# A change to a kernel

A Trainium2 kernel in Tile. Each change is traced through the code before it is run; then its result is given, and at the end why.

## The reference

~~~python
import jax, jax.numpy as jnp
from jax import lax
import numpy as np
D_MODEL = 1024
BATCH = 1
SEQ = 2048
DEPTH = 1
N_MIXERS = 2
MLSTM_HEADS = 4
MLSTM_DK = 128
MLSTM_DV = D_MODEL // MLSTM_HEADS
MLSTM_CHUNK = 128
QK_WIDTH = MLSTM_HEADS * MLSTM_DK
V_WIDTH = MLSTM_HEADS * MLSTM_DV
N_GATE_COLS = 4 * MLSTM_HEADS
MLSTM_IN_WIDTH = 2 * QK_WIDTH + 2 * V_WIDTH + N_GATE_COLS
FORGET_BIAS = 3.0
POOL_WINDOWS = (2, 4, 8, 16)
POOL_GROUPS = len(POOL_WINDOWS)
POOL_GROUP_WIDTH = D_MODEL // POOL_GROUPS
D_FF = 4 * D_MODEL
PLE_DIM = 256
N_MLSTM_LAYERS = (DEPTH + N_MIXERS - 1) // N_MIXERS
N_POOL_LAYERS = DEPTH // N_MIXERS
EPS = 1e-6
kernel_name = 'hybrid_mlstm_pool_encoder'
def rmsnorm(x, gain):
    x32 = x.astype(jnp.float32)
    y = x32 * lax.rsqrt(jnp.mean(jnp.square(x32), axis=-1, keepdims=True) + EPS)
    return (y * gain.astype(jnp.float32)).astype(x.dtype)
def mlstm_scan(q, k, v, i_pre, f_pre):
    B, H, S, DK = q.shape
    DV = v.shape[-1]
    L = MLSTM_CHUNK
    NC = S // L
    def chunks(t):
        return jnp.moveaxis(t.reshape((B, H, NC, L) + t.shape[3:]), 2, 0)
    qc, kc, vc = chunks(q), chunks(k), chunks(v)
    ic = chunks(i_pre)
    bc = jnp.cumsum(chunks(jax.nn.log_sigmoid(f_pre)), axis=-1)
    lower = jnp.tril(jnp.ones((L, L), dtype=bool))
    def step(carry, xs):
        C, n, m = carry
        q_, k_, v_, i_, b_ = xs
        b_last = b_[..., -1]
        log_d = jnp.where(lower, b_[..., :, None] - b_[..., None, :] + i_[..., None, :], -jnp.inf)
        log_inter = b_ + m[..., None]
        m_t = jnp.maximum(log_inter, jnp.max(log_d, axis=-1))
        d = jnp.exp(log_d - m_t[..., None])
        inter = jnp.exp(log_inter - m_t)
        s = jnp.einsum('bhtd,bhsd->bhts', q_, k_) * d
        num = jnp.einsum('bhts,bhsv->bhtv', s, v_) + inter[..., None] * jnp.einsum('bhtd,bhvd->bhtv', q_, C)
        den = jnp.sum(s, axis=-1) + inter * jnp.einsum('bhtd,bhd->bht', q_, n)
        h = num / jnp.maximum(jnp.abs(den), jnp.exp(-m_t))[..., None]
        log_w = b_last[..., None] - b_ + i_
        m_new = jnp.maximum(b_last + m, jnp.max(log_w, axis=-1))
        w = jnp.exp(log_w - m_new[..., None])
        decay = jnp.exp(b_last + m - m_new)
        C = decay[..., None, None] * C + jnp.einsum('bhsv,bhsd->bhvd', w[..., None] * v_, k_)
        n = decay[..., None] * n + jnp.einsum('bhs,bhsd->bhd', w, k_)
        return (C, n, m_new), h
    init = (jnp.zeros((B, H, DV, DK), jnp.float32),
            jnp.zeros((B, H, DK), jnp.float32),
            jnp.zeros((B, H), jnp.float32))
    _, hs = lax.scan(step, init, (qc, kc, vc, ic, bc))
    return jnp.moveaxis(hs, 0, 2).reshape(B, H, S, DV)
def mlstm_mixer(xn, w_in, b_gates, head_norm, w_out):
    B, S, _ = xn.shape
    u = xn @ w_in
    q, k, v, o, g = jnp.split(u, [QK_WIDTH, 2 * QK_WIDTH, 2 * QK_WIDTH + V_WIDTH,
                                  2 * QK_WIDTH + 2 * V_WIDTH], axis=-1)
    q = q.reshape(B, S, MLSTM_HEADS, MLSTM_DK).transpose(0, 2, 1, 3).astype(jnp.float32)
    k = (k.reshape(B, S, MLSTM_HEADS, MLSTM_DK).transpose(0, 2, 1, 3).astype(jnp.float32)
         * (MLSTM_DK ** -0.5))
    v = v.reshape(B, S, MLSTM_HEADS, MLSTM_DV).transpose(0, 2, 1, 3).astype(jnp.float32)
    g = g.reshape(B, S, 4, MLSTM_HEADS).astype(jnp.float32) + b_gates.astype(jnp.float32)
    g = g.transpose(2, 0, 3, 1)
    h_fwd = mlstm_scan(q, k, v, g[0], g[1])
    flip = lambda t: jnp.flip(t, axis=2)
    h_bwd = flip(mlstm_scan(flip(q), flip(k), flip(v), flip(g[2]), flip(g[3])))
    h = (h_fwd + h_bwd).transpose(0, 2, 1, 3)
    h = h * lax.rsqrt(jnp.mean(jnp.square(h), axis=-1, keepdims=True) + EPS)
    h = h * head_norm.astype(jnp.float32).reshape(MLSTM_HEADS, MLSTM_DV)
    h = h.reshape(B, S, V_WIDTH) * jax.nn.sigmoid(o.astype(jnp.float32))
    return h.astype(xn.dtype) @ w_out
def pool_mixer(xn, w_in, w_grp, scale, w_out):
    B, S, D = xn.shape
    u = (xn @ w_in).astype(jnp.float32)
    cs = jnp.concatenate([jnp.zeros((B, 1, D), jnp.float32), jnp.cumsum(u, axis=1)], axis=1)
    t = jnp.arange(S)
    pooled = []
    for gi, win in enumerate(POOL_WINDOWS):
        c0, c1 = gi * POOL_GROUP_WIDTH, (gi + 1) * POOL_GROUP_WIDTH
        lo = jnp.clip(t - win // 2, 0, S)
        hi = jnp.clip(t + win - win // 2, 0, S)
        csg = cs[:, :, c0:c1]
        mean = (csg[:, hi] - csg[:, lo]) / (hi - lo).astype(jnp.float32)[None, :, None]
        pooled.append(mean)
    y = jnp.concatenate(pooled, axis=-1) - u
    y = jnp.einsum('bsgc,gcd->bsgd', y.reshape(B, S, POOL_GROUPS, POOL_GROUP_WIDTH),
                   w_grp.astype(jnp.float32)).reshape(B, S, D)
    y = y * scale.astype(jnp.float32)
    return y.astype(xn.dtype) @ w_out
def sqrelu_mlp(xn, w1, w2):
    return jnp.square(jax.nn.relu(xn @ w1)) @ w2
def setup_inputs(seed: int = 0) -> dict:
    key = jax.random.key(seed)
    ks = jax.random.split(key, 24)
    def nrm(k, shape, fan_in):
        return jax.random.normal(k, shape, jnp.float32) * (fan_in ** -0.5)
    def gain(k, shape):
        return 1.0 + 0.05 * jax.random.normal(k, shape, jnp.float32)
    nA, nB = N_MLSTM_LAYERS, N_POOL_LAYERS
    gate_base = jnp.array([0.0, FORGET_BIAS, 0.0, FORGET_BIAS], jnp.float32)[None, :, None]
    return {
        'x': jax.random.normal(ks[0], (BATCH, SEQ, D_MODEL), jnp.float32),
        'p': jax.random.normal(ks[1], (DEPTH, BATCH, SEQ, PLE_DIM), jnp.float32),
        'norm_mix': gain(ks[2], (DEPTH, D_MODEL)),
        'norm_mlp': gain(ks[3], (DEPTH, D_MODEL)),
        'norm_ple': gain(ks[4], (DEPTH, D_MODEL)),
        'norm_final': gain(ks[5], (D_MODEL,)),
        'mlstm_w_in': nrm(ks[6], (nA, D_MODEL, MLSTM_IN_WIDTH), D_MODEL),
        'mlstm_b_gates': gate_base + 0.1 * jax.random.normal(ks[7], (nA, 4, MLSTM_HEADS), jnp.float32),
        'mlstm_head_norm': gain(ks[8], (nA, V_WIDTH)),
        'mlstm_w_out': nrm(ks[9], (nA, V_WIDTH, D_MODEL), V_WIDTH),
        'pool_w_in': nrm(ks[10], (nB, D_MODEL, D_MODEL), D_MODEL),
        'pool_w_grp': nrm(ks[11], (nB, POOL_GROUPS, POOL_GROUP_WIDTH, POOL_GROUP_WIDTH), POOL_GROUP_WIDTH),
        'pool_scale': gain(ks[12], (nB, D_MODEL)),
        'pool_w_out': nrm(ks[13], (nB, D_MODEL, D_MODEL), D_MODEL),
        'mlp_w1': nrm(ks[14], (DEPTH, D_MODEL, D_FF), D_MODEL),
        'mlp_w2': nrm(ks[15], (DEPTH, D_FF, D_MODEL), D_FF),
        'ple_w': nrm(ks[16], (DEPTH, PLE_DIM, D_MODEL), PLE_DIM),
        'ple_gate_w': nrm(ks[17], (DEPTH, D_MODEL, D_MODEL), D_MODEL),
        'ple_gate_b': 0.02 * jax.random.normal(ks[18], (DEPTH, D_MODEL), jnp.float32),
    }
def reference(x, p, norm_mix, norm_mlp, norm_ple, norm_final,
              mlstm_w_in, mlstm_b_gates, mlstm_head_norm, mlstm_w_out,
              pool_w_in, pool_w_grp, pool_scale, pool_w_out,
              mlp_w1, mlp_w2, ple_w, ple_gate_w, ple_gate_b):
    h = x
    for i in range(DEPTH):
        xn = rmsnorm(h, norm_mix[i])
        j = i // N_MIXERS
        if i % N_MIXERS == 0:
            mix = mlstm_mixer(xn, mlstm_w_in[j], mlstm_b_gates[j], mlstm_head_norm[j], mlstm_w_out[j])
        else:
            mix = pool_mixer(xn, pool_w_in[j], pool_w_grp[j], pool_scale[j], pool_w_out[j])
        h = h + mix
        h = h + sqrelu_mlp(rmsnorm(h, norm_mlp[i]), mlp_w1[i], mlp_w2[i])
        gate = jax.nn.sigmoid((rmsnorm(h, norm_ple[i]) @ ple_gate_w[i] + ple_gate_b[i]).astype(jnp.float32))
        h = h + (gate * (p[i] @ ple_w[i]).astype(jnp.float32)).astype(h.dtype)
    return rmsnorm(h, norm_final)
_drawn_inputs = setup_inputs
def setup_inputs(seed=0):
    import zlib
    import numpy as np
    out = dict(_drawn_inputs(seed))
    spreads = {}
    factors = {'norm_ple': 23.113, 'ple_gate_b': 57.812}
    for name, (base, spread) in spreads.items():
        noise = np.random.default_rng([zlib.crc32(name.encode()), seed]).standard_normal(out[name].shape)
        drawn = base * np.exp(spread * noise) if base else spread * noise
        out[name] = __import__('jax').numpy.asarray(drawn.astype(out[name].dtype))
    for name, factor in factors.items():
        out[name] = (out[name] * factor).astype(out[name].dtype)
    return out
~~~

## The kernel

This version passes the check below. Parts that the changes do not touch are left out, as marked.

~~~python
from contextlib import ExitStack
import concourse.bass as bass
import concourse.tile as tile
from concourse import mybir
from concourse.masks import make_identity
from concourse._compat import with_exitstack
F32 = mybir.dt.float32
F32R = mybir.dt.float32r
AF = mybir.ActivationFunctionType
ALU = mybir.AluOpType
AX = mybir.AxisListType
PSUM = bass.MemoryType.PSUM
DRAM = bass.MemoryType.DRAM
P = 128
S = 2048
D = 1024
KD = D // P
NC = S // P
H = 4
DK = 128
DV = 256
DVE = DV + 1
DVX = DV + 2
# ... lines 24 to 30 stand in the diff
def hybrid_mlstm_kernel(
    ctx: ExitStack,
    tc: tile.TileContext,
    x: bass.AP,
    p: bass.AP,
    norm_mix: bass.AP,
    norm_mlp: bass.AP,
    norm_ple: bass.AP,
    norm_final: bass.AP,
    w_in: bass.AP,
    b_gates: bass.AP,
    head_norm: bass.AP,
    w_out: bass.AP,
    w1: bass.AP,
    w2: bass.AP,
    ple_w: bass.AP,
    gate_w: bass.AP,
    gate_b: bass.AP,
    out: bass.AP,
):
    nc = tc.nc
    x, p, out = x[0], p[0, 0], out[0]
    w_in, w_out, w1, w2, ple_w, gate_w = (w[0] for w in (w_in, w_out, w1, w2, ple_w, gate_w))
    const = ctx.enter_context(tc.tile_pool(name="const", bufs=1))
    dram = ctx.enter_context(tc.tile_pool(name="dram", bufs=1, space=DRAM))
    psm = ctx.enter_context(tc.tile_pool(name="psm", bufs=1, space=PSUM))
    sb = ctx.enter_context(tc.tile_pool(name="sb", bufs=1))
    def ps_mm(name):
        return psm.tile([P, 512], F32, tag="mm", bufs=4, name=name)
    def ps_tr(name):
        return psm.tile([P, 512], F32, tag="tr", bufs=3, name=name)
    def ps_s(name):
        return psm.tile([P, 512], F32, tag="s", bufs=1, name=name)
    def Ht(name, shape, dt=F32):
        return sb.tile(shape, dt, tag="H", bufs=NH, name=name)
    def Ot(name, shape, dt=F32):
        return sb.tile(shape, dt, tag="O", bufs=NO, name=name)
    def St(name, shape, dt=F32):
        return sb.tile(shape, dt, tag="S", bufs=6, name=name)
    class Engine:
        def __init__(self, engine):
            self.engine, self.last, self.strict = engine, None, False
        def __getattr__(self, name):
            f = getattr(self.engine, name)
            def call(*a, **kw):
                if self.strict and self.last is not None:
                    with tc.issue_after(self.last.ins):
                        r = f(*a, **kw)
                else:
                    r = f(*a, **kw)
                self.last = r
                return r
            return call
    def strict(*engines):
        for e in (V, A, TE):
            e.strict = e in engines
    V, A, G, TE, SP = Engine(nc.vector), Engine(nc.scalar), nc.gpsimd, Engine(nc.tensor), nc.sync
    rowc = {}
    table = {"set": None, "last": None}
    def in_order(f):
        if table["last"] is None:
            table["last"] = f()
        else:
            with tc.issue_after(table["last"].ins):
                table["last"] = f()
    def act(o_, i_, func, **kw):
        name = "sigmoid" if func == AF.Sigmoid else "exp_ln"
        if name == "exp_ln" and table["set"] != name:
            in_order(lambda: A.preload_act_table_set("natural_log_exp_and_others"))
        table["set"] = name
        in_order(lambda: A.activation(o_, i_, func, **kw))
    in_order(lambda: A.preload_act_table_set("natural_log_exp_and_others"))
    table["set"] = "exp_ln"
    ident = const.tile([P, P], F32, name="ident")
    make_identity(nc, ident)
    ones = const.tile([P, P], F32, name="ones")
    G.memset(ones, 1.0)
    gains = {nm: const.tile([P, KD], F32, name=f"g_{nm}") for nm in ("mix", "hn", "ple")}
    def gain_load(nm, g):
        SP.dma_start(gains[nm], g.rearrange("(k p) -> p k", p=P))
# ... lines 111 to 113 left out
    v_d = dram.tile([NC, P, D], F32, name="v_d")
    og_d = dram.tile([NC, P, KD, P], F32, name="og_d")
    cb_d = dram.tile([NC, P, 2, H, DVX], F32, name="cb_d")
    h1_d = dram.tile([NC, P, D], F32, name="h1_d")
# ... lines 118 to 171 left out
    def rows_w(w, r0):
        return Weight(w[r0:r0 + P, :], [P, D])
# ... lines 174 to 199 left out
    class Prep:
# ... lines 201 to 206 left out
        def dma(self):
            if self.raw is None:
                self.raw = []
                for j in range(4):
                    t = Ot("raw", [P, D])
                    SP.dma_start(t, self.load(j))
                    self.raw.append(t)
        def square(self, j):
            if j == 0:
                self.ss, self.xs = small("ss"), []
            xs = Ht("xs", [P, D])
# ... lines 218 to 236 left out
        def dma1(self, j):
            self.raw = self.raw or []
            t = Ot("raw", [P, D])
            SP.dma_start(t, self.load(j))
            self.raw.append(t)
        def norm1(self, j):
            ss = small("ss1")
            xs = Ht("xs", [P, D])
# ... lines 245 to 274 left out
    def shuffle(dst, m, srcs, tile_=Ht):
# ... lines 276 to 278 left out
        for q in range(4):
            G.dma_start(dst[8 * m:8 * m + 8, :, q].rearrange("b i e -> i b e"),
# ... lines 281 to 290 left out
    class Early(Prep):
# ... lines 292 to 297 left out
        def norm(self):
            ss = small("sse4")
            junk = Ht("junk", [P, D])
# ... lines 301 to 324 left out
    gcol = const.tile([P, P], F32, name="gcol")
    wcol = const.tile([P, P], F32, name="wcol")
    ecol = const.tile([P, P], F32, name="ecol")
    dcb = const.tile([P, P], F32, name="dcb")
# ... lines 329 to 424 left out
        def __init__(self, left, B_, n, after, prep=None):
# ... lines 426 to 472 left out
    def store(c, dst, src):
        (SP if c >= 8 else G).dma_start(dst, src)
    def k_shuffle(t, h, c0):
        for m in range(2):
# ... lines 477 to 480 left out
            if h == H - 1:
                for a in range(4):
                    (G if c0 >= 8 else SP).dma_start(kt_d[(c0 + 2 * m) * P:(c0 + 2 * m + 2) * P, a].rearrange("(b i) e -> i b e", i=32),
# ... lines 484 to 507 left out
    def v_groups(prs, blk, c0, n, ws, nk):
        gate = c0 + n == D
# ... lines 510 to 568 left out
    def gate_prep():
# ... lines 570 to 623 left out
        G.dma_start(dc_d.unsqueeze(1), dec)
        G.dma_start(dcb, dc_d.partition_broadcast(P))
# ... lines 626 to 630 left out
        for d in range(2):
            prt = slice(64 * d, 64 * d + 64)
            G.dma_start(nm_d[:, d].rearrange("c h t -> h c t"), nM[prt])
        it = z(13)
        act(it, nM, AF.Exp, bias=m0)
        for d in range(2):
            G.dma_start(in_d[:, d].rearrange("c h t -> h c t"), it[64 * d:64 * d + 64])
# ... lines 638 to 659 left out
    def v_load(c):
        t = Ht("vst", [P, D])
        SP.dma_start(t, v_d[c])
        return t.rearrange("p (h v) -> p h v", h=H)
    def v_split(t, eng=None, m=G):
# ... lines 665 to 682 left out
    def bwd_steps(c):
# ... lines 684 to 690 left out
        def two():
# ... lines 692 to 694 left out
            for i in range(2):
                G.dma_start(cb_d[c - 1, :, i], r[i].bitcast(F32))
        return [load, one, two]
    ta_d = dram.tile([4, 2, P, 2, 512], F32, name="ta_d")
    class TokensA(Right1):
# ... lines 700 to 707 left out
        def make(self, m):
# ... lines 709 to 711 left out
            def store(nm):
                G.dma_start(ta_d[int(nm[1]) - 1, m], s[nm])
            def t1():
                new("T1")
                for i in range(2):
                    t, (h2, l2), (h1, l1) = s["T1"][:, i], self.parts("B12", 2 * m + i), self.parts("B11", 2 * m + i)
                    d = St("d", [P, 512])
                    V.tensor_tensor(t, h2.bitcast(F32), h1.bitcast(F32), op=sub_)
                    V.tensor_tensor(d, l2.bitcast(F32), l1.bitcast(F32), op=sub_)
                    V.tensor_tensor(t, t, d, op=add_)
                store("T1")
            def less(nm, a, b):
                def f():
                    new(nm)
                    for i in range(2):
                        t = s[nm][:, i]
                        if a[0] == "T":
                            for n_, x_ in enumerate(self.parts(b, 2 * m + i)):
                                V.tensor_tensor(t, s[a][:, i] if n_ == 0 else t, x_.bitcast(F32), op=sub_)
                        else:
                            h_, l_ = self.parts(a, 2 * m + i)
                            V.tensor_tensor(t, h_.bitcast(F32), s[b][:, i], op=sub_)
                            V.tensor_tensor(t, t, l_.bitcast(F32), op=add_)
                    store(nm)
                return f
            return [t1, less("T2", "B22", "T1"), less("T3", "T2", "B11"), less("T4", "B21", "T2")]
        def zload(self, nm):
            for m in range(2):
                self.z[nm, m] = Ot("z", [P, 2, 512])
                SP.dma_start(self.z[nm, m], ta_d[int(nm[1]) - 1, m])
    def pair_job(B_, blk, col, finish, scale=None):
        e = {}
        def after(i, ps):
            t = St("ev", [P, 512])
            if i in (0, 2, 3, 6):
                if scale is None:
                    A.copy(t, ps)
                else:
                    A.activation(t, ps, AF.Copy, scale=scale)
                if i < 6:
                    e[i] = t
                else:
                    finish(t, 1, 0)
            else:
                t = e.pop({1: 0, 4: 3, 5: 2}[i])
                if scale is None:
                    V.tensor_tensor(t, ps, t, op=add_)
                else:
                    V.scalar_tensor_tensor(t, ps, scale, t, op0=ALU.mult, op1=add_)
                finish(t, *{1: (0, 0), 4: (1, 1), 5: (0, 1)}[i])
        left = LeftW(w_in, col)
        return Job7(left, B_, 4, after)
    def kq_pair(B_, blk, qk, hp):
        yy = {}
        def finish(t, i, l):
            h, c0 = 2 * hp + i, blk * 8 + 4 * l
            t = t.rearrange("p (c t) -> p c t", c=4)
            SP.dma_start(kq_d[c0:c0 + 4, :, qk, h, :].rearrange("c p t -> p c t"), t)
            if qk:
                return
            if l not in yy:
                yy[l] = [Ht("y", [P, 2, 8, 2, 32]), 0]
            y = yy[l][0]
            for m in range(2):
                V.transpose(y[:, m, :, i, :], t[:, 2 * m:2 * m + 2].rearrange("p c (b i) -> p (c b) i", i=32))
            yy[l][1] += 1
            if yy[l][1] == 2:
                for m in range(2):
                    for a in range(4):
                        G.dma_start(kt_d[(c0 + 2 * m) * P:(c0 + 2 * m + 2) * P, a, 64 * hp:64 * hp + 64].rearrange("(b i) e -> i b e", i=32),
                                    y[32 * a:32 * a + 32, m].rearrange("i b h j -> i b (h j)"))
        return pair_job(B_, blk, (QC if qk else KC) + hp * 256, finish, None if qk else DK ** -0.5)
    def o_pair(B_, blk, jp):
        def finish(t, i, l):
            j, c0 = 2 * jp + i, blk * 8 + 4 * l
            act(t, t, AF.Sigmoid)
            V.tensor_scalar_mul(t, t, gains["hn"][:, j:j + 1])
            SP.dma_start(og_d[c0:c0 + 4, :, j, :].rearrange("c p t -> p c t"), t.rearrange("p (c t) -> p c t", c=4))
        return pair_job(B_, blk, OC + jp * 256, finish)
    wo = [rows_w(w_out, k * P) for k in range(KD)]
    class Chunk:
# ... lines 793 to 799 stand in the diff
            SP.dma_start(self.kq, kq_d[c])
            self.mb = Ht("mb", [P, 2, H, P])
            SP.dma_start(self.mb, nm_d[c].partition_broadcast(P))
            self.ib = Ht("ib", [P, 2, H, P])
            SP.dma_start(self.ib, in_d[c].partition_broadcast(P))
        def dma1(self):
# ... lines 806 to 816 stand in the diff
            c = self.c
            self.og = Ot("og", [P, KD, P])
            SP.dma_start(self.og, og_d[c])
            self.xt = Ot("xt", [P, D])
            SP.dma_start(self.xt, x[c * P:(c + 1) * P, :])
        def scores(self):
            self.pS = ps_s("pS")
            for h in range(H):
                TE.matmul(self.pS[:, h * P:(h + 1) * P], self.kq[:, 0, h], self.kq[:, 1, h], start=True, stop=True)
        def pre(self):
            for d in range(2):
                G.tensor_tensor(self.ib[:, d], self.kq[:, 1], self.ib[:, d], op=ALU.mult)
        def exps(self):
            for d in range(2):
                for h in range(H):
# ... lines 832 to 839 stand in the diff
                V.tensor_tensor(self.mb[:, d], self.pS.rearrange("p (h t) -> p h t", h=H), self.mb[:, d], op=ALU.mult)
                A.copy(self.pT[0][:, d], self.mb[:, d])
            for d in range(2):
                V.tensor_tensor(self.pT[1][:, d], self.mb[:, d], self.pT[0][:, d].bitcast(F32), op=ALU.subtract)
            self.nt = [None, None]
        def q_split(self):
            self.qs = [Ht("qsh", [P, 2, H, P], F32R), Ht("qsl", [P, 2, H, P], F32R)]
            split(self.qs[0], self.qs[1], self.ib, G)
        def wk_split(self):
            if self.c < NC - 1:
                self.wk = wk_of(self.kt, 0, self.c)
        def nums(self, d):
            C = Chunk.Cs if d == 0 else self.cb
            self.nt[d] = Ht("nt", [P, H, DVE])
            for h in range(H):
                pn = ps_mm("pn")[:, :DVX]
                mm3(pn, self.pT[0][:, d, h], self.pT[1][:, d, h], self.vx[0][:, h], self.vx[1][:, h], True, C is None)
                if C is not None:
                    mm3(pn, self.qs[0][:, d, h], self.qs[1][:, d, h], C[0][:, h], C[1][:, h], False, True)
                A.copy(self.nt[d][:, h], pn[:, :DVE])
        def state(self):
            if self.c < NC - 1:
                Chunk.Cf = state_update(Chunk.Cf, self.wk, self.vx, 0, self.c)
                Chunk.Cs = [Ht("Chi", [P, H, DVX], F32R), Ht("Clo", [P, H, DVX], F32R)]
                A.copy(Chunk.Cs[0], Chunk.Cf)
        def state_lo(self):
            if self.c < NC - 1:
                V.tensor_tensor(Chunk.Cs[1], Chunk.Cf, Chunk.Cs[0].bitcast(F32), op=ALU.subtract)
        def norm(self):
            c, nt = self.c, self.nt
            rd = small("rd")
            for d in range(2):
                den = nt[d][:, :, DV]
                r = rd[:, d * H:(d + 1) * H]
                V.scalar_tensor_tensor(r, den, -1.0, den, op0=ALU.mult, op1=ALU.max)
                V.tensor_tensor(r, r, cols(ecol, d, c), op=ALU.max)
            V.reciprocal(rd, rd)
            ss = self.ss = self.ss or small("ssh")
            jk = Ht("jk", [P, H, DV])
            for h in range(H):
                a, b = nt[0][:, h, 0:DV], nt[1][:, h, 0:DV]
                A.activation(a, a, AF.Copy, scale=rd[:, h:h + 1])
                V.scalar_tensor_tensor(a, b, rd[:, H + h:H + h + 1], a, op0=ALU.mult, op1=ALU.add)
                A.activation(jk[:, h], a, AF.Square, scale=1.0 / 16.0, accum_out=ss[:, h:h + 1])
            self.hr = jk
        def norm_end(self):
            rh = self.rh = rstd(self.ss[:, :self.nss], self.nss)
            jk, nt = self.hr, self.nt
            for h in range(H):
                A.activation(jk[:, h], nt[0][:, h, 0:DV], AF.Copy, scale=rh[:, h:h + 1])
        def transposes(self):
            hf = self.hr.rearrange("p h v -> p (h v)")
            self.hi = Ht("hThi", [P, KD, P], F32R)
            self.lo = Ht("hTlo", [P, KD, P], F32R)
            for g4 in range(2):
                pt = ps_tr("pth")
                for j in range(4):
                    k = g4 * 4 + j
                    TE.transpose(pt[:, j * P:(j + 1) * P], hf[:, k * P:(k + 1) * P], ident)
                ks = slice(g4 * 4, g4 * 4 + 4)
                V.tensor_tensor(self.og[:, ks], pt.rearrange("p (k t) -> p k t", t=P), self.og[:, ks], op=ALU.mult)
                split(self.hi[:, ks], self.lo[:, ks], self.og[:, ks], V)
        def out(self, n):
            ps = ps_mm("pso")
            sl = slice(n * 512, (n + 1) * 512)
            for k in range(KD):
                mm3(ps, self.hi[:, k], self.lo[:, k], wo[k].hi[:, sl], wo[k].lo[:, sl], k == 0, k == KD - 1)
            V.tensor_tensor(self.xt[:, sl], ps, self.xt[:, sl], op=ALU.add)
            if n == 1:
                SP.dma_start(h1_d[self.c], self.xt)
    hid_d = dram.tile([NQ, P, 2, NF // 2, 256], F32, name="hid_d")
    x0_d = dram.tile([2, KD, P, 512], F32, name="x0_d")
    tz_d = dram.tile([4, 2, P, 2, 512], F32, name="tz_d")
    class Left1(LeftW):
        def __init__(self, f):
            super().__init__(w1, f * 256)
    class Left2(Left):
        def __init__(self, q, p0, n):
            super().__init__(n)
            self.q, self.p0 = q, p0
# ... lines 920 to 966 left out
    class Tokens0(Right1):
        rows = staticmethod(lambda d, t: d[t])
        def steps(self, t):
            s = {}
            def load():
                s["raw"] = Ot("raw", [P, D])
                SP.dma_start(s["raw"], h1_d[t])
            def square(chunk):
                chunk.ss, chunk.nss = small("ssh"), H + 1
                A.activation(Ht("xs", [P, D]), s["raw"], AF.Square, scale=1.0 / 32.0, accum_out=chunk.ss[:, H:H + 1])
            def norm(chunk):
                s["xs"] = Ht("xs", [P, D])
# ... lines 979 to 1009 left out
    class Early_row(Early):
        def norm(self):
            ss = small("sse4")
            junk = Ht("junk", [P, D])
# ... lines 1014 to 1018 left out
    class Tokens1(Right1):
# ... lines 1020 to 1023 left out
        def at(self, nm, m, tile_=Ht):
            return shuffled(self.e[int(nm[2]) - 1].d, 2 * (int(nm[1]) - 1) + m, tile_)
        def sums(self, m):
# ... lines 1027 to 1030 left out
            def t():
                t3 = Ot("z", [P, 2, 512])
                G.tensor_tensor(t3, s["B22"], s["B12"], op=sub_)
                G.tensor_tensor(s["B12"], s["B12"], s["B11"], op=sub_)
                G.tensor_tensor(s["B22"], s["B22"], s["B12"], op=sub_)
                G.tensor_tensor(s["B21"], s["B21"], s["B22"], op=sub_)
                for i, x_ in enumerate((s["B12"], s["B22"], t3, s["B21"])):
                    G.dma_start(tz_d[i, m], x_)
# ... lines 1039 to 1046 left out
    def up_job(blk, B_, f):
# ... lines 1048 to 1068 left out
        return Job7(left, B_, 4, after, left.preps(G))
    def down_job(q, pairs, rows):
        e, o = {}, []
        def add_to(i):
            G.dma_start(rows(h1_d, 2 * q + i), o[i], accum_op=add_)
# ... lines 1074 to 1113 left out
    class Early_h:
        def __init__(self, t0):
            self.d = dram.tile([32, 32, 4, 64], F32, name=f"h2{t0}_d")
        def put(self, m, h2):
# ... lines 1118 to 1120 left out
            for q in range(4):
                G.dma_start(self.d[16 * m:16 * m + 16, :, q].rearrange("b i e -> i b e"),
# ... lines 1123 to 1129 left out
    class Tok:
        def __init__(self, t, pt, e):
            self.t, self.pt, self.e = t, pt, e
        def load(self):
            self.h2 = (Ht if self.t < 2 else Ot)("h2", [P, D])
            SP.dma_start(self.h2, ple_rows(h1_d, self.t))
        def norm(self):
            ss, self.r = small("ss1"), small("rt", 4)[:, 0:1]
            A.activation(Ht("jn", [P, D]), self.h2, AF.Square, scale=1.0 / 32.0, accum_out=ss[:, 0:1])
            rstd(ss[:, :1], 1, self.r)
        def tr(self, i):
            if i == 0:
                self.hi, self.lo = Ht("xTh", [P, KD, P], F32R), Ht("xTl", [P, KD, P], F32R)
            if self.e:
                ks = slice(4 * i, 4 * i + 4)
                hi, lo = (x_[:, ks].rearrange("p k (q t) -> p k q t", q=4) for x_ in (self.hi, self.lo))
                split(hi, lo, self.e.z[i][:, self.t % 2])
                return
            pt, ks = ps_s("pt"), slice(4 * i, 4 * i + 4)
            for k in range(4):
                TE.transpose(pt[:, k * P:(k + 1) * P], self.h2[:, (4 * i + k) * P:(4 * i + k + 1) * P], ident)
            split(self.hi[:, ks], self.lo[:, ks], pt.rearrange("p (k t) -> p k t", t=P))
        tr0, tr1 = (lambda self: self.tr(0)), (lambda self: self.tr(1))
        def gate(self, n):
            sl = slice(n * 512, (n + 1) * 512)
            self.pg = pg = ps_mm("pg")
            for k in range(KD):
                mm3(pg, self.hi[:, k], self.lo[:, k], wgt[k].hi[:, sl], wgt[k].lo[:, sl], k == 0, k == KD - 1)
        def half(self, n, gate=True):
            if n == 0:
                self.ss = small("ssf")
            if gate:
                self.gate(n)
            sl, pg = slice(n * 512, (n + 1) * 512), self.pg
            tk = slice((self.t % 4) * P, (self.t % 4 + 1) * P)
            pl = ps_tr("pl")
            for k in range(2):
                mm3(pl, self.pt.hi[:, k, tk], self.pt.lo[:, k, tk], wpl[k].hi[:, sl], wpl[k].lo[:, sl], k == 0, k == 1)
            g, h = St("g", [P, 512]), self.h2[:, sl]
            V.scalar_tensor_tensor(g, pg, self.r, rowc["gb"][:, sl], op0=ALU.mult, op1=ALU.add)
            act(g, g, AF.Sigmoid)
            V.tensor_tensor(g, pl, g, op=ALU.mult)
            V.tensor_tensor(h, g, h, op=ALU.add)
            A.activation(g, h, AF.Square, scale=1.0 / 32.0, accum_out=self.ss[:, n:n + 1])
        def fin(self):
            V.tensor_tensor(self.ss[:, 2:3], self.ss[:, 0:1], self.ss[:, 1:2], op=ALU.add)
            r = rstd(self.ss[:, 2:3], 1)
            parts = 2 if self.t == NC - 1 else 1
            for n in range(parts):
                sl = slice(n * D // parts, (n + 1) * D // parts)
                V.scalar_tensor_tensor(self.h2[:, sl], self.h2[:, sl], r[:, 0:1], rowc["nf"][:, sl], op0=ALU.mult, op1=ALU.mult)
                if self.t < NC - 2:
                    G.dma_start(ple_rows(out_t, self.t)[..., sl], self.h2[:, sl])
                else:
                    for i in range(4):
                        (SP if i < 2 else A).dma_start(ple_rows(out_t, self.t)[i, :, sl], self.h2[32 * i:32 * i + 32, sl])
    def x_tile(t):
        return x[t * P:(t + 1) * P, :]
    pa = {1: [Prep(lambda j, s=s: x_tile(8 + s * 4 + j), gains["mix"]) for s in range(2)],
          0: [Early(lambda j, s=s: x_tile(s * 4 + j), gains["mix"], f"mix{s}_d") for s in range(2)]}
    jobs = {}
    seq = []
    for b in (1, 0):
        jobs[b, "v"] = v_jobs(pa[b], b)
        if b == 1:
            continue
        jobs[b, "k"] = [slab_job(pa[b], b, KC + h * P, kq_evac(0, h)) for h in range(H)]
        jobs[b, "q"] = [slab_job(pa[b], b, QC + h * P, kq_evac(1, h), (ps_mm, (ps_tr, ps_mm)[b])) for h in range(H)]
        jobs[b, "o"] = [slab_job(pa[b], b, OC + j * P, o_evac(j)) for j in range(KD)]
    o, q = jobs[0, "o"], jobs[0, "q"]
    qa = Job([j.groups[0] for j in q], [w for j in q for w in j.weights])
    qb = Job([j.groups[1] for j in q])
    fin = Job([], o[6].weights + o[7].weights)
    xa = TokensA(pa[1])
    kp, qp, op_ = [[f(xa, 1, *x_) for x_ in xs_] for f, xs_ in (
        (kq_pair, [(0, 0), (0, 1)]), (kq_pair, [(1, 0), (1, 1)]), (o_pair, [(0,), (1,), (2,), (3,)]))]
    pairs1 = kp + qp + op_
    seq = [jobs[0, "v"][1], jobs[0, "v"][0]] + jobs[0, "k"] + o[:6] + [qa, fin]
    strict(V, A, TE)
    v0 = jobs[1, "v"][0]
# ... lines 1210 to 1216 stand in the diff
    for sl in halves:
        pb_ = ps_mm("prow")
        TE.matmul(pb_, ones[0:1], row1[:, sl], start=True, stop=True)
        rowc["mix"].append((pb_, sl))
    v0.weights[0].dma()
    p0.dma1(1)
    for w in v0.weights[1:]:
        w.dma()
    p0.dma1(2)
    p0.dma1(3)
    p0.norm1(0)
    row = Ht("row_mix", [P, D])
    for pb_, sl in rowc["mix"]:
        A.copy(row[:, sl], pb_)
    rowc["mix"] = [(row, slice(0, D))]
    v0.weights[0].prep()
    p0.tr1(0)
    v0.weights[1].prep()
    v0.weights[2].prep()
    p0.norm1(1)
    v0.weights[3].prep()
    v0g = list(v0.groups)
    v0g[0]()
    p0.tr1(1)
    pa[1][1].dma()
    v0g[1]()
    p0.norm1(2)
    p1 = pa[1][1]
    p1.square(0)
    p1.square(1)
    v0g[2]()
    gain_load("mix", norm_mix[0])
    gain_load("hn", head_norm[0])
    p0.tr1(2)
    p0.norm1(3)
    p1.square(2)
    p1.square(3)
    v0g[3]()
    p0.tr1(3)
    p1.scale()
    strict()
    v0.groups = [lambda: weave(v0g[4:5], pa[1][1].steps()[2:])] + v0g[5:]
    pairs1[0].side.append(lambda: gate_rows(1))
    pairs1[1].side.append(gate_bias)
    for n, pr in ((0, pa[0][0]), (2, pa[0][1])):
        e = pr.early()
        pairs1[n].side += e[0:2]
        pairs1[n + 1].side += e[2:6]
    order = [bn for _, bn, _ in SEVEN]
    f1, f2 = pairs1[0], pairs1[-1]
    vj = jobs[1, "v"][1]
    mk = [xa.make(m) for m in range(2)]
    vj.side += [f for i in range(4) for f in (mk[0][i], mk[1][i])]
    fp = [f for fs in f1.prep[:LEAD] for f in fs]
    vj.side += [f1.left.dma, lambda: xa.zload("T2"), lambda: xa.zload("T1")] + fp[:2] + [lambda: xa.split("T2")] + fp[2:] + [
        lambda: xa.split("T1")]
    f1.post[0] += [lambda: xa.zload("T3"), lambda: xa.zload("T4")]
    f1.post[1] += [lambda: xa.split("T3")]
    f1.post[2] += [lambda: xa.split("T4")]
    w0 = jobs[0, "v"][1].weights
    pairs1[-2].side += pa[0][0].gets()
    pairs1[-2].side += [lambda w=w: w.dma(Ot) for w in w0[:3]]
    t0, t1 = pa[0][0].trs(), pa[0][1].gets()
    for i, fs in enumerate(([w0[0].prep, w0[1].prep] + t0[:2], t0[2:6], t0[6:] + [w0[2].prep, lambda: w0[3].dma(Ot)], t1[:2] + [lambda: w0[4].dma(Ot)],
                            t1[2:], [w0[3].prep], [w0[4].prep])):
        f2.post[i] += fs
    u1, u0 = jobs[0, "v"]
    u0.groups = [lambda: weave(u0g[:4], pa[0][1].trs())] + (u0g := list(u0.groups))[4:9] + [
        lambda: gate_rows(0)] + u0g[9:10] + [gate_prep] + u0g[10:]
    bw = []
    for c in range(NC - 1, 0, -1):
        bw.append(bwd_steps(c))
    steps = [bw[0][0]]
    for i, s in enumerate(bw):
        nl = bw[i + 1][0] if i + 1 < len(bw) else (lambda: None)
        steps += [lambda s=s, nl=nl: (nl(), s[1]()), s[2]]
    o = jobs[0, "o"]
    u1g = list(u1.groups)
    u1.groups = [u1g[0], steps[0], u1g[1], lambda: gate_col("w", wcol), u1g[2], steps[1], u1g[3],
                 lambda: weave(u1g[4:], [steps[2], lambda: (gate_col("g", gcol), gate_col("em", ecol))] + steps[3:8])]
# ... lines 1297 to 1299 left out
    for at, f in zip(slots, steps[8:]):
# ... lines 1301 to 1318 left out
    TR = (
        "D1 a0 D c0 o6a a1 o6b o7a v0 p0 S0 a2 o7b b0 c1 e0 d_ S k0 w0 a3 q0 b1 c2 p_ a4 n0 c3 e s d1 d2 sl k w a5 "
        "n1 v b2 q m d c4 a6 me b3 c5 p a7").split()
    z = ch[0]
    tr = {"o6a": o[6].groups[0], "o6b": o[6].groups[1], "o7a": o[7].groups[0], "o7b": o[7].groups[1], "D": z.dma, "D1": z.dma1, "p0": z.pre, "v0": z.split_v,
# ... lines 1324 to 1334 left out
    def row_load(nm, src):
        rowc[nm] = Ht(f"row_{nm}", [P, D])
# ... lines 1337 to 1377 left out
        up[0][1 + i * 12 // len(side)].side.append(f)
    lastu = up[0][-1]
    up[0][-2].side += [lambda: x1.zload(order[0]), lambda: x1.zload(order[1])]
    for i, nm in enumerate(order):
        lastu.post[i].append(lambda nm=nm: x1.split(nm))
        if i + 2 < 7:
            lastu.post[i].insert(0, lambda nm=order[i + 2]: x1.zload(nm))
    ENTER = [0, 0, 4, 8, 10, 13, 16, 19, 21, 24, 27, 29, 32, 35, 40, 40]
    pairs = [Right2(i) for i in range(NF // 2)]
    n = ENTER[-1] + NQ
    down = [down_job(s % NQ, [pr for pr, e in zip(pairs, ENTER) if e <= s < e + NQ], (x0 if s % NQ < 4 else x1).rows)
            for s in range(n)]
    for i in range(2, NF // 2):
        e0, e1 = ENTER[i - 1], ENTER[i]
        if i >= NF // 2 - 2:
            e0, e1 = (35, 38) if i == NF // 2 - 2 else (38, 40)
        down[max(e0 - 1, 0)].side.append(pairs[i].dma)
        steps = pairs[i].preps()
        for j, f in enumerate(steps):
            down[e0 + j * (e1 - e0) // len(steps)].side.append(f)
    for pr in pairs[:2]:
        up[1][-2].side.append(pr.dma)
        up[1][-1].side += pr.preps()
    pp = [Early_p(t) for t in (0, 4, 8, 12)]
    eh = [None, None] + [Early_h(t) for t in range(4, NC, 2)]
    toks = [Tok(t, pp[t // 4], eh[t // 2]) for t in range(NC)]
    gp = [lambda k=k: wgt[k].prep(None, gains["ple"][:, k:k + 1]) for k in range(KD)]
    for g in range(4):
        down[16 + 4 * g].side.append(pp[g].dma)
        down[18 + 4 * g].side.append(pp[g].put)
    late = {41: [wgt[0].dma, wgt[1].dma],
            42: [gp[0], gp[1], wgt[2].dma, toks[0].load],
            43: [gp[2], wgt[3].dma, wgt[4].dma, toks[1].load, toks[0].norm],
            44: [gp[3], gp[4], wgt[5].dma, toks[2].load, lambda: row_load("gb", gate_b[0])],
            45: [gp[5], wgt[6].dma, wgt[7].dma, pp[0].get, toks[1].norm, toks[3].load],
            46: [gp[6], gp[7], toks[0].tr0, pp[0].split],
            47: [wpl[0].dma, wpl[1].dma, toks[0].tr1, lambda: row_load("nf", norm_final)]}
    down[30].side.append(lambda: gain_load("ple", norm_ple[0]))
    for s, fs in late.items():
        down[s].side += fs
    run7(up[0] + up[1] + down, 2 * NF // 2 + 4)
    for t in range(NC):
        nx = toks[t + 1] if t + 1 < NC else None
        if nx:
            nx.tr0()
        if t == 0:
            toks[t].gate(0)
            pg0 = toks[t].pg
            nx.tr1()
            toks[t].gate(1)
            pg1 = toks[t].pg
            wpl[0].prep()
            wpl[1].prep()
            toks[t].pg = pg0
        g, i = t // 4 + 1, t % 4
        toks[t].half(0, t > 0)
        if t + 4 < NC:
            toks[t + 4].load()
        if nx and t > 0:
            nx.tr1()
        if i == 2 and t + 2 < NC:
            pp[g].split()
        if i == 0 and t + 4 < NC:
            pp[g].get()
        if t == 0:
            toks[t].pg = pg1
        toks[t].half(1, t > 0)
        if t > 0:
            toks[t - 1].fin()
        if t + 2 < NC:
            toks[t + 2].norm()
        if t % 2 and t + 4 < NC:
            for m in range(2):
                eh[t // 2 + 2].put(m, (toks[t + 3].h2, toks[t + 4].h2))
        if t % 2 == 0 and t >= 2 and t + 2 < NC:
            eh[t // 2 + 1].get()
    toks[NC - 1].fin()
_INS = ["x", "p", "norm_mix", "norm_mlp", "norm_ple", "norm_final", "mlstm_w_in", "mlstm_b_gates",
        "mlstm_head_norm", "mlstm_w_out", "mlp_w1", "mlp_w2", "ple_w", "ple_gate_w", "ple_gate_b"]
def kernel(**inputs):
# ... lines 1458 to 1464 stand in the diff
        arrays[f"in_{name}"] = a
        args.append(nc.dram_tensor(f"in_{name}", a.shape, mybir.dt.from_np(a.dtype), kind="ExternalInput").ap())
    o = nc.dram_tensor("out_0", (1, S, D), F32, kind="ExternalOutput").ap()
    with tile.TileContext(nc) as tc:
        hybrid_mlstm_kernel(tc, *args, o)
    r = _run(nc, [arrays], core_ids=[0])
    return r.results[0]["out_0"]
~~~

## The check

Each version is built for the chip and then run in the instruction-level simulator with its race detector on. The run must end, and the outputs must be finite and agree with the reference within bounds. A version can fail by a data race, a semaphore race, a deadlock, NaN or inf, wrong values, a read of memory that it has not written, or a refusal by the build. The simulator fills memory that was never written with NaN and refuses most reads of bytes that still belong to an earlier tile. Tile gives a tile its slot at its first write; tiles of one tag take their slots in the order in which the code first writes them, while other ready work may be reordered; a deadlock over slots is found when the kernel is built.

## Change 1, to the kernel above

~~~diff
--- before.py
+++ after.py
@@ -24,7 +24,7 @@
 DFF = 4096
 PLE = 256
 EPS = 1e-6
-NH = 39
+NH = 43
 NO = 7
 QC, KC, VC, OC, GC = 0, 512, 1024, 2048, 3072
 @with_exitstack
@@ -793,7 +793,7 @@
         Cf = Cs = None
         ss, nss = None, H
         def __init__(self, c):
-            self.c = c
+            self.c, self.cb = c, None
         def dma(self):
             c = self.c
             self.kq = Ht("kq", [P, 2, H, P])
@@ -806,11 +806,12 @@
             c = self.c
             self.v = v_load(c)
             self.kt = kt_load(c)
-            self.cb = None
-            if c < NC - 1:
+        def dma_c(self):
+            if self.c < NC - 1:
                 self.cb = [Ht(nm, [P, H, DVX], F32R) for nm in ("Chi", "Clo")]
-                for i in range(2):
-                    G.dma_start(self.cb[i], cb_d[c, :, i].bitcast(F32R))
+                with tc.issue_after(self.sel.ins):
+                    for i in range(2):
+                        G.dma_start(self.cb[i], cb_d[self.c, :, i].bitcast(F32R))
         def split_v(self):
             self.vx = v_split(self.v, V)
         def dma2(self):
@@ -832,8 +833,9 @@
                     i = d * 64 + h * NC + self.c
                     act(self.mb[:, d, h], self.mb[:, d, h], AF.Exp, bias=gcol[:, i:i + 1])
                 sgn = 1 if d == 0 else -1
-                G.affine_select(out=self.mb[:, d], in_=self.mb[:, d], pattern=[[0, H], [sgn, P]],
-                                compare_op=ALU.is_ge, fill=0.0, base=0, channel_multiplier=-sgn)
+                self.sel = G.affine_select(out=self.mb[:, d], in_=self.mb[:, d], pattern=[[0, H], [sgn, P]],
+                                           compare_op=ALU.is_ge, fill=0.0, base=0, channel_multiplier=-sgn)
+            self.dma_c()
         def weights(self):
             self.pT = [Ht("pTh", [P, 2, H, P], F32R), Ht("pTl", [P, 2, H, P], F32R)]
             for d in range(2):
@@ -1210,7 +1212,7 @@
     v0.ready = True
     p0 = pa[1][0]
     p0.dma1(0)
-    row1 = const.tile([1, D], F32, name="row1")
+    row1 = Ht("row1", [P, D])[0:1]
     SP.dma_start(row1, norm_mix[0].unsqueeze(0))
     halves = [slice(n * 512, (n + 1) * 512) for n in range(2)]
     rowc["mix"] = []
@@ -1458,7 +1460,7 @@
     import numpy as _np
     import concourse.bacc as _bacc
     from concourse.bass_utils import run_bass_kernel_spmd as _run
-    nc = _bacc.Bacc("TRN2", target_bir_lowering=False, num_devices=1)
+    nc = _bacc.Bacc("TRN2", target_bir_lowering=False, num_devices=1, dynamic_dma_scratch_size=4096)
     arrays, args = {}, []
     for name in _INS:
         a = _np.ascontiguousarray(inputs[name])
~~~

### Trace

1. Hunks.
   - `NH` goes 39 to 43: the slot count of tag "H" in `sb`.
   - `Chunk.__init__` sets `self.cb` to None.
   - `dma1` loses its cb part. The new `dma_c` allocates "Chi"/"Clo" (tag H, [P, 4, 258] F32R) and loads `cb_d[self.c, :, i]` on the gpsimd queue under `issue_after(self.sel.ins)`.
   - `exps` keeps the `affine_select` result as `self.sel` and calls `dma_c`.
   - `row1` moves from `const` [1, D] to row 0 of an H tile [P, D].
   - `Bacc` gets `dynamic_dma_scratch_size=4096`.

2. Does the space still fit? The largest printed H tile is [P, H, DVX], 4*258*4 = 4128 B, a multiple of 32. H therefore grows by 4*4128 = 16512 B per partition. `row1` in const gave back 1024*4 = 4096 B. The Trainium skill's SBUF page puts the DMA-descriptor scratch at 16 KiB of the 224 KiB, so 4096 returns 12288 B. Freed: 16384. Net growth: 128 B per partition.

   Printed parts after the change:
   - H: 43*4128 = 177504
   - O: 7*4096 = 28672
   - S: 6*2048 = 12288
   - `ident`, `ones`, `gcol`, `wcol`, `ecol`, `dcb`: 6*512 = 3072
   - three gains: 3*32 = 96

   Sum 221632. The limit is about 225,100 (a little under 229376 - 4096), which leaves about 3,500 B for the unseen tiles (`small` among them). Before, the same sum left 128 B more. Whether those tiles take more than that is in left-out lines. Only a total in the last 128 B of the old room would be refused, so this stays a small residual.

3. Can the smaller scratch hold the descriptors? By the skill's DMA page a descriptor is 16 B and each ring side occupies 16 partitions. If the 4096 B are per partition, a partition holds 256 descriptors. The fragmented gpsimd transfers seen:
   - `shuffle`: `dst[8 * m:8 * m + 8, :, q]` with "b i e -> i b e", 8*32 = 256 runs.
   - `kt_d` stores: 32 partitions by 8 blocks, 256 runs of 64 floats.
   - `Early_h.put`: 16*32 = 512 runs.
   - `dec`: 128 four-byte items.
   - `nm_d`: 64 rows.
   - cb: 128 rows of 4128 B, cut into at most a few pieces each.

   The outer size 32 or 128 is divisible by 16, so the runs spread over 16 engines: 512/16 = 32 data descriptors plus a completion one. That is well under 256 on each engine. The builder's own rule for this parameter is not printed, and the skill does not say how it is checked. No printed transfer comes near the size.

4. Is `self.cb` set before `nums(1)` reads it? `nums` does `C = Chunk.Cs if d == 0 else self.cb`. Chunk 0: `TR` runs `e0` first and `n1` much later, with `e0` read as `z.exps` by its pattern beside `v0`, `p0` (its dictionary line is left out). So `cb` is the two-tile list by then. Middle chunk, say 7: its `exps` makes the mask that `weights` multiplies into `self.mb`, and `pT` from `weights` feeds the same `nums`. Thus exps precedes nums for any chunk whose numbers are right. Chunk 15: `self.c < NC - 1` is false, `cb` stays None from the constructor, and `mm3` closes with `C is None`, as before.

   The removed `self.cb = None` in `dma1` matters too: had it remained, a `dma1` after `exps` would have erased the load. It is gone.

5. Is `self.sel` valid? The loop assigns it for d = 0 and d = 1, and the call to `dma_c` stands after the loop, so the last select counts. `G` is `nc.gpsimd` itself, unwrapped; its results are not elsewhere printed with `.ins`, while V, A and TE results are (`self.last.ins`). Whether `affine_select` returns such an object is not shown on any printed line; the other builders' results have it. The edge points backwards in program order: loads after select, both on gpsimd's queue. No cycle can come from that edge alone.

6. Who writes the bytes `cb_d[c]`? `bwd_steps(c)` stores `cb_d[c - 1, :, i]` from `r[i].bitcast(F32)`, for c from 15 down to 1, so entries 14 to 0. The reads are for c = 0 to 14: all covered. The bitcast sits on the DRAM side as before and sizes match: [P, 4, 258] each. For chunk 0 the load moved later than its old place at `D1`, farther behind the store for c = 1. Tile tracks the DRAM tile's write-then-read, so the wait is on completion, not on queue position. In-DMA dtype equals F32R on both sides, and gpsimd is in any case the engine that may cast.

7. Does the new order of first writes on tag H lock? In chunk 0's order `TR`, `... n0 c3 e s d1 d2 sl k w a5 n1 ...`, take `e` as the next chunk's exps and `d1` as its loads (the map is left out). There the old order put v, then Chi/Clo at `d1`; the new one puts Chi/Clo at `e`, before the state's own tiles at `s` and before v. At the end of `d1` the same tiles are live as before. Between `e` and `d1` at most two more are live, while the tag has four more slots. For chunk 0 the pair starts later, so its lifetime shrinks.

   The other reading, where `e` belongs to an already loaded chunk, only delays the pair. In either reading a schedule in program order needs no more than 39 + 2 slots. That closes the queue question as well: a gpsimd DMA held for a slot waits on readers of older tiles, which stand earlier in the code.

8. Is `row1` sound in H? `Ht("row1", [P, D])[0:1]` is [1, 1024]. The DMA writes all of it; both matmuls read `row1[:, sl]`, [1, 512], against `ones[0:1]`, [1, 128], both starting at partition 0. Rows 1 to 127 are never read here. PSUM output is [P, 512], one bank. The slot is freed after the second matmul, and the `row` tile comes later. One extra tile at the start meets four extra slots. Any further use of `row1` would be in left-out lines; it would merely hold the slot longer.

9. Could the pair's load collide with gpsimd work near it? `pre` and `q_split` use `self.ib`; the select uses `self.mb`; none names `cb`. Dependencies on a reused slot are tracked by the tile release, so no unordered pair arises.

10. Weighing. No certain fault was found. The residual risks are the 128 B net growth and the reduced scratch, both refusals or stalls at build if met. The riskiest new access is `nums(1)` reading `self.cb` after the moved load; it is closed by `self.dma_c()` at the end of `exps`, ahead of `weights`. The forecast is that the version should pass.

Verdict before the run: it passes the check (chance of passing: 80 in 100).

### Result

The version passed the check.

## Why change 1 passed

A near version gave wrong values:

~~~text
output 0 (1, 2048, 1024): relative error 2.995e-02 (under 2e-2 is asked for); farthest at (0, 254, 688): 2.0055699348449707 for -0.14099004864692688
~~~

From that version to this one:

~~~diff
--- before.py
+++ after.py
@@ -794,5 +794,5 @@
         ss, nss = None, H
         def __init__(self, c):
-            self.c = c
+            self.c, self.cb = c, None
         def dma(self):
             c = self.c
@@ -807,5 +807,4 @@
             self.v = v_load(c)
             self.kt = kt_load(c)
-            self.cb = None
         def dma_c(self):
             if self.c < NC - 1:
~~~

The place most easily broken is the path from load to use of `self.cb`. The load moved from `dma1` to `dma_c`, called at the end of `exps`, but `nums(1)` still picks `C = ... self.cb` and skips the second `mm3` when `C is None`. The later part of `TR` reads `e s d1 d2 sl k w a5 n1`. The map of those keys is left out, but the two versions differ only in where `self.cb` is set to None, and that changes the values only if some chunk's `dma1` is traced after its `exps` and before its `nums(1)`.

The near version kept `self.cb = None` in `dma1`. There the pair was loaded and then forgotten, and the backward inter-chunk term fell out of numerator and denominator with no error. Its message fits: relative error 2.995e-02, farthest at token 254, in chunk 1. Chunk 0, whose `D1` stands before `e0`, would keep its pair.

This version sets None once, in `self.c, self.cb = c, None`, before any load; chunk 15 alone keeps it. In the kernel before the change the reset was harmless, because the load followed it inside `dma1`. The deciding rule comes from the code: a Python attribute is read when `nums` is traced, so the last assignment counts.

On a chip. No chip run of this version is shown, and a pass in the simulator leaves that open.

The trace in hindsight. The forecast was right. Step 4 decided it: "a dma1 after `exps` would have erased the load" is what the near version shows.

One false detail, in step 3: "The outer size 32 or 128 is divisible by 16" does not cover its own `nm_d` item. `rearrange("c h t -> h c t")` puts H = 4 outermost, so by the skill's rule four engines take 16 data descriptors each, still far below 256.

The sums of step 2 recount correctly. The result settles its room for unseen tiles, the builder's acceptance of the 4096 scratch, and step 5's doubt about `.ins` on the select. Steps 4 and 7 rested on the left-out `TR` map; "39 + 2 slots" in step 7 was a guess no printed count proves.

To carry over. When a load is moved out of a method that also resets its handle, check every remaining assignment of that handle against the trace order of load and use; a None that selects a shorter path gives wrong values without an error.
